# A change to a kernel

A Trainium2 kernel in raw Bass. Each change is traced through the code before it is run; then its result is given, and at the end why.

## The inputs

From the reference program:

~~~python
D_MODEL = 1024
BATCH = 1
SEQ = 512
DEPTH = 1
CHUNK = 64
Q_BLOCK = 128
EPS = 1e-6
SB_HEADS = 8
SB_HEAD_DIM = 64
SB_WIDTH = SB_HEADS * SB_HEAD_DIM
MLA_HEADS = 8
MLA_NOPE_DIM = 64
MLA_ROPE_DIM = 32
MLA_V_DIM = 64
MLA_Q_LORA = 384
MLA_KV_LORA = 256
MLA_QK_DIM = MLA_NOPE_DIM + MLA_ROPE_DIM
MLA_WIDTH = MLA_HEADS * MLA_V_DIM
ROPE_THETA = 10000.0
N_BRANCH = 2
IN_SPLIT_SIZES = (SB_WIDTH, SB_WIDTH, SB_WIDTH, SB_WIDTH,
                  MLA_Q_LORA, MLA_KV_LORA, MLA_ROPE_DIM, MLA_WIDTH,
                  N_BRANCH * D_MODEL)
IN_COLS = sum(IN_SPLIT_SIZES)
DEPTH_2 = 2
N_MIXERS = 2
N_HEADS = 16
HEAD_DIM = D_MODEL // N_HEADS
CONV_WIDTH = 3
D_FF = 4 * D_MODEL
PLE_DIM = 256
N_ATTN = (DEPTH_2 + 1) // 2
N_CONV = DEPTH_2 // 2
RMS_EPS = 1e-6
NEG_INF = -1e30
_drawn_inputs = setup_inputs
def setup_inputs(seed=0):
    out = dict(first_inputs(seed))
    for name, value in second_inputs(seed + 1).items():
        if name != "x":
            out[name + "_2"] = value
    return out
def setup_inputs(seed=0):
    import zlib
    import numpy as np
    out = dict(_drawn_inputs(seed))
    spreads = {}
    factors = {'norm_in_g': 8.0, 'b_gate': 5.283, 'q_norm_g': 8.0, 'kv_norm_g': 8.0, 'norm_f_g': 4.138}
    for name, (base, spread) in spreads.items():
        noise = np.random.default_rng([zlib.crc32(name.encode()), seed]).standard_normal(out[name].shape)
        drawn = base * np.exp(spread * noise) if base else spread * noise
        out[name] = __import__('jax').numpy.asarray(drawn.astype(out[name].dtype))
    for name, factor in factors.items():
        out[name] = (out[name] * factor).astype(out[name].dtype)
    return out
~~~

## The kernel

This version passes the check below. Parts that the changes do not touch are left out, as marked.

~~~python
from contextlib import ExitStack
import concourse.bass as bass
import numpy as np
from concourse import mybir
F32 = mybir.dt.float32
F32R = mybir.dt.float32r
BF16 = mybir.dt.bfloat16
ALU = mybir.AluOpType
ACT = mybir.ActivationFunctionType
AX = mybir.AxisListType.X
P = 128
S = 512
D = 1024
KT = D // P
TT = S // P
HD = 64
# ... lines 17 to 19 left out
ROPE = 32
# ... lines 21 to 25 left out
MASKED = -float(2.0 ** 100)
SOFTPLUS_LINEAR = 20.0
UNIT = 2048
CONST_COLS = dict(ident=128, ones=128, sel=16, rope=S, strict=128, tri=128, negones=128, foxmask=128, sbmask=128,
                  mlarows=2 * S)
# ... lines 31 to 37 stand in the diff
    for name, n in CONST_COLS.items():
        out[name] = slice(at, at + n)
        at += n
    return out, at
def constants():
    cols, width = const_offsets()
    c = np.zeros((P, width), np.float32)
    row, col = np.arange(P)[:, None], np.arange(P)[None, :]
    c[:, cols["ident"]] = np.eye(P)
    c[:, cols["tri"]] = np.where(row >= col, -1.0, 0.0)
    c[:, cols["negones"]] = -1.0
    c[:, cols["ones"]] = 1.0
    c[:, cols["strict"]] = np.where(row < col, 1.0, 0.0)
    c[:, cols["sbmask"]] = np.where(row < col, 0.0, MASKED)
    c[:, cols["foxmask"]] = np.where(col <= row, 0.0, MASKED)
    token = np.arange(S)[None, :]
    tile, second = token // P == np.arange(TT)[:, None], token % P >= CHUNK
    c[0:TT, cols["mlarows"]] = np.concatenate([tile & ~second, np.where(tile & second, MASKED, 0.0)], axis=1)
    for h in range(FOX_HEADS):
        c[h, cols["sel"].start + h] = 1.0
        c[32 + h, cols["sel"].start + h] = 1.0
    half = ROPE // 2
    inv_freq = (np.float32(10000.0) ** (-np.arange(half, dtype=np.float32) / np.float32(half))).astype(np.float32)
    ang = np.arange(S, dtype=np.float32)[None, :] * inv_freq[:, None]
    cos, sin = np.cos(ang), np.sin(ang)
    c[0:64, cols["rope"]] = 1.0
    c[64:96, cols["rope"]] = np.concatenate([cos, cos])
    c[96:128, cols["rope"]] = np.concatenate([-sin, sin])
    return c
SB_Q, SB_K, SB_V, SB_GATE, C_Q = 0, 512, 1024, 1536, 2048
# ... lines 68 to 70 left out
UNIT_GROUPS = [
    ("sb_qk", 4, 2, 1), ("sb_v", 2, 4, 1), ("sb_gate", 2, 2, 1),
# ... lines 73 to 75 left out
    ("o_mla", 2, 4, 1), ("w_out", 4, 2, 1), ("fox_qk", 2, 2, 2), ("fox_v", 3, 4, 1),
    ("fox_qk_next", 5, 2, 2), ("fox_v_last", 1, 2, 1), ("fox_qk_last", 1, 2, 2),
    ("fox_out", 4, 2, 2),
    ("mlp0", 32, 2, 1), ("ple_gate0", 4, 2, 1),
    ("conv_in", 12, 2, 1), ("conv_out", 4, 2, 1),
    ("mlp1", 32, 2, 1), ("ple_gate1", 4, 2, 1),
]
EXTRA_TILES = {"sb_qk": 2 + KT, "fox_v": 1, "fox_out": 2, "mlp0": 4, "ple_gate0": 4, "conv_out": 2, "mlp1": 4,
               "ple_gate1": 4}
FILLERS = ("mlp0", "ple_gate0", "mlp1", "ple_gate1")
# ... lines 86 to 90 left out
        self.landed = []
# ... lines 92 to 105 left out
class Place:
    def __init__(self, tab, name, j, i=0, per=0, passes=1, ahead=0):
        assert per % 2 == 0
        self.tab, self.i, self.per, self.passes = tab, i, per, passes
        self.at = tab.first[name] + j + ahead
        self.slot = self.at % 2
        self.exists = self.at < tab.count
        self.u = self.at + per * i
    def column(self, column, v):
        step = 0
        if self.passes > 1 and self.per:
            step = column[v + self.per] - column[v]
            assert all(column[v + self.per * n] == column[v] + step * n for n in range(self.passes))
        return column[v] + step * self.i
    @property
    def landed(self):
        return self.column(self.tab.landed, self.at)
    @property
    def tile(self):
        return self.column(self.tab.tile, self.at)
    @property
    def bank(self):
        assert self.passes == 1 or not self.per or (self.tab.tile[self.at + self.per] - self.tab.tile[self.at]) % 4 == 0
        return self.tab.tile[self.at] % 4
    @property
    def freed(self):
        if self.at < 2:
            return None
        return self.tab.end[self.at - 2] if self.passes == 1 else self.column(self.tab.tile, self.at - 1)
# ... lines 135 to 137 left out
    def add(self, name, k=1):
        self.n[name] = self.n.get(name, 0) + k
        return self.n[name]
    def __getitem__(self, name):
        return self.n.get(name, 0)
def hybrid_block_kernel(nc, ins, out):
    tab = UnitTable()
    ccols, cwidth = const_offsets()
    ctx = ExitStack()
    with ctx:
        def sb(name, shape, dt=F32):
            return ctx.enter_context(nc.sbuf_tensor(name, shape, dt))
        def sem(name):
            return ctx.enter_context(nc.semaphore(name))
        raw = sb("raw_weights", [P, 2, UNIT])
        wsp = sb("split_weights", [P, 2, 2, UNIT], F32R)
        act_a = sb("act_a", [P, 2, KT, S], F32R)
# ... lines 155 to 167 left out
        tmp = sb("tmp", [P, 4, S])
# ... lines 169 to 177 left out
        banks = [ctx.enter_context(nc.psum_tensor(f"bank{i}", [P, S], F32)) for i in range(8)]
# ... lines 179 to 186 left out
        G_F, G_BGATE, G_Q, G_KV, G_IN = 120, 128, 144, 147, 149
        vec_raw = work[:, 8 * S:8 * S + 3 * P].rearrange("p (a n) -> p a n", a=3)
        def wt(i):
            return work[:, bass.ds(i * S, S)]
        X = 24
        def col(c):
# ... lines 193 to 205 stand in the diff
        const_split = sem("const_split")
        prologue_ready = sem("prologue_ready")
        stash_saved = sem("stash_saved")
        stash_back = sem("stash_back")
        sq_done = sem("sq_done")
# ... lines 211 to 216 left out
        x_ready = sem("x_ready")
        in_hi = sem("in_hi")
        in_ready = sem("in_ready")
# ... lines 220 to 257 left out
        for kind in ("sb", "mla", "fox"):
            ATT[kind] = {n: sem(f"{kind}_{n}") for n in (
# ... lines 260 to 269 left out
        conv_in = by_k(ins["w_conv_in_2"][0])
        def slot_of(s, k, n):
            return raw[:, s, 0:k * n].rearrange("p (k n) -> p k n", k=k)
        def first_bank(tile):
            return banks[4 + tile % 4]
# ... lines 275 to 290 left out
        DVE_FOX = "m0 m1 c0 c1 m2 y0 p0 m3 m4 p1 c2 s2 c3 p2 p3 m5 m6 m7 y1 p4 p5 g0 p6 p7 x0 x1 s3 g1"
        PE_NEAR = "z0 z1 z2 g0 g1 t0 t1 z3 g2 z4 t2 z5 g3 t3 z6 g4 t4 t5 v0 g5 z7 g6 g7 t6 t7 v1"
        ACT_NEAR = "y0 e0 e1 p0 p1 e2 w0 w1 e3 p2 p3 e4 e5 e6 p4 p5 y1 r0 e7 p6 p7 s2 r1"
        DVE_NEAR = "m0 m1 m2 m3 p0 y0 c0 c1 p1 p2 m4 m5 p3 m6 c2 p4 y1 m7 p5 g0 x0 x1 p6 p7 c3 s2 g1"
        PE_LAST = "z0 z1 z2 t0 z3 g0 t1 g1 t2 g2 t3 z4 z5 z6 g3 t4 z7 g4 v0 t5 g5 t6 t7 g6 v1"
        ACT_LAST = "o0 o1 e0 s1 p0 e1 y0 e2 o2 e3 p1 o3 w0 p2 y1 o4 p3 e4 o5 w1 e5 o6 e6 e7 p4 p5 r0 p6 p7 r1"
        DVE_LAST = "m0 o0 m1 m2 o1 p0 m3 s1 o2 y0 p1 o3 c0 p2 m4 o4 y1 p3 o5 m5 c1 m6 m7 c2 c3 p4 p5 o6 g0 p6 p7 g1"
        ACT_MLA_LAST = "e0 e1 y1 p0 e2 p1 w0 e3 p2 p3 w1 e4 e5 p4 o0 e6 p5 o1 e7 p6 r0 p7 o2 r1"
        DVE_MLA_LAST = "m0 m1 m2 m3 p0 p1 p2 m4 p3 m5 c0 c1 c2 y1 m6 p4 c3 m7 p5 o0 p6 g0 o1 p7 x0 x1 o2 g1"
# ... lines 300 to 309 left out
        def steps(order):
            return [(w[0], int(w[1:])) for w in order.split()]
        TILES = {"sb": dict(q=0, k=4, v=8, gate=12), "mla": dict(q=8, k=16, v=28, gate=24), "fox": dict(q=0, k=8, v=16)}
# ... lines 313 to 315 left out
        SCALE = {"sb": HD ** -0.5, "fox": HD ** -0.5, "mla": QK ** -0.5}
        def both_parts(hh, second):
            if hh:
                rows = act_b[:, :, 4:6, :]
                return rows[:, :, 0, :] if second == 2 else act_b[:, :, :, :].rearrange("p a k n -> p (a k) n")[:, 4:14:9, :]
# ... lines 321 to 325 left out
        def halves(hh):
            return slice(hh * HD, (hh + 1) * HD), slice((1 - hh) * HD, (2 - hh) * HD)
# ... lines 328 to 334 left out
        def projection_raw(following):
            at = 18 if following.startswith("mlp") else 8
            return work[:, at * S:(at + 2) * S]
        def projection(hl):
            return head_v[:, hl, :, :, :].rearrange("p a k n -> p (a k n)")
        def output_tile(kind, i):
            return wt(TILES[kind]["k"] + 2 * i if kind == "mla" else TILES[kind]["q"] + i)
# ... lines 342 to 352 stand in the diff
        BOTH = 5
        FIRST_UNITS = [(u, k) for k in range(BOTH) for u in (0, 1)] + [(u, k) for u in (0, 1) for k in range(BOTH, KT)]
        SUM_BEFORE = (1, KT - 2)
        SCALED = 4
        OUT_X, OUT_E, EG = 8, X, 16
        def token_major(at):
            return work[:, at * S:(at + KT) * S].rearrange("p (a n) -> p a n", a=TT)
        def valid(kt):
            return slice(kt * P, S)
        def stick_hi(act, A, h, r, offset):
# ... lines 363 to 368 left out
            nc.scalar.activation(act_b[:, 0, kt, valid(kt)], tmp[:, kt, valid(kt)], ACT.Copy).then_inc(A["part_hi"], 1)
        @block.sync
        def _(sp):
            def load(pl, dst, src, first=True):
                if first and pl.at >= 2:
                    sp.wait_ge(w_split, pl.u - 1)
                    sp.nop(nofuse=True)
                sp.dma_start(dst, src).then_inc(raw_landed[pl.slot], 16)
            def loop(name, passes, per, source, k=KT, n=256):
                with sp.Fori(0, passes) as i:
                    for j in range(per):
                        pl = Place(tab, name, j, i, per, passes)
                        load(pl, slot_of(pl.slot, k, n), source(i, j))
# ... lines 382 to 405 stand in the diff
                .then_inc(late_landed, 16)
            row = 0
            for name, n in (("norm_f_g", 8), ("b_gate", 16), ("q_norm_g", 3), ("kv_norm_g", 2)):
                v = ins[name] if name == "norm_f_g" else ins[name][0]
                sp.dma_start(vec_raw[row:row + n, 1, :], rows(v, n)).then_inc(late_landed, 16)
# ... lines 411 to 414 left out
            sp.dma_start(wf_raw[:, :].rearrange("p (k n) -> p k n", k=KT),
                         attn_in[:, :, 3 * D:3 * D + FOX_HEADS]).then_inc(late_landed, 16)
            with sp.Fori(1, 2) as i:
                for j in range(2):
                    pl = Place(tab, "sb_qk", j, i, 2, 2)
                    sp.wait_ge(w_split, pl.u - 1)
                    sp.nop(nofuse=True)
                    sp.dma_start(slot_of(pl.slot, KT, 256), w_in_cols(SB_Q)(i, j)).then_inc(raw_landed[pl.slot], 16)
            sp.wait_ge(in_ready, KT)
            sp.dma_start(x_stash, work[:, X * S:(X + KT) * S]).then_inc(stash_saved, 16)
            loop("sb_v", 1, 2, w_in_cols(SB_V))
            loop("sb_gate", 1, 2, w_in_cols(SB_GATE))
            loop("gate0", 2, 2, w_in_cols(GATES))
            for name, c in (("mla_gate", MLA_GATE), ("c_qkv", C_Q)):
                for j in range(2):
                    pl = Place(tab, name, j)
                    load(pl, slot_of(pl.slot, KT, 256), w_in[:, :, c + 256 * j:c + 256 * j + 256])
            pl = Place(tab, "c_rope", 0)
            load(pl, slot_of(pl.slot, KT, 160), w_in[:, :, C_Q + 512:MLA_GATE])
            o_sb = by_k(ins["w_o_sb"][0])
            for j in range(2):
                pl = Place(tab, "o_sb", j)
                load(pl, slot_of(pl.slot, 4, 512), o_sb[:, :, 512 * j:512 * j + 512])
# ... lines 438 to 447 left out
            for j in range(2):
                pl = Place(tab, "q_up", j)
                for h in range(4):
                    src = q_up[:, :, QK * (4 * j + h):QK * (4 * j + h + 1)]
                    dst = raw[:, pl.slot, 0:3 * 512].rearrange("p (k h n) -> p k h n", k=3, h=4)[:, :, h, :]
                    if h == 0:
                        load(pl, dst[:, :, 0:96], src)
                    else:
                        load(pl, dst[:, :, 0:96], src, first=False)
# ... lines 457 to 476 left out
            for j in range(4):
                if j == 2:
                    sp.wait_ge(ATT["mla"]["o_ready"], MLA_HEADS // 2)
                    sp.dma_start(work[:, X * S:(X + KT) * S], x_stash).then_inc(stash_back, 16)
# ... lines 481 to 524 left out
            def load_out(pl, j):
                for part in range(2):
                    rows = slice(4 * part, 4 * part + 4)
# ... lines 528 to 553 left out
            sp.wait_ge(x_ready, 2 * KT)
            load_projection("ple_gate0", 0, 1)
            embed_gate(0)
            sp.wait_ge(x_ready, 3 * KT)
            embedding(1)
            def conv_source(i, j):
                part, half = j % 3, j // 3
                return conv_in[:, :, bass.ds((D, 2 * D, 0)[part] + 512 * i + 256 * half, 256)]
            loop("conv_in", 2, 6, conv_source)
            conv_out = by_k(ins["w_conv_out_2"][0])
            loop("conv_out", 2, 2, lambda i, j: conv_out[:, :, bass.ds(512 * i + 256 * j, 256)])
            load_projection("mlp1", 1, 0)
            mlp(1)
            sp.wait_ge(x_ready, 5 * KT)
            load_projection("ple_gate1", 1, 1)
            embed_gate(1)
            for a in range(TT):
                for half in range(2):
                    cols = slice(half * D // 2, (half + 1) * D // 2)
                    sp.wait_ge(out_tile, 2 * a + half + 1)
                    sp.dma_start(out[0, a * P:(a + 1) * P, cols], token_major(OUT_X)[:, a, cols]).then_inc(out_saved, 16)
            sp.wait_ge(out_saved, 16 * 2 * TT)
        @block.tensor
        def _(pe):
            n = Steps()
            def weights(pl, hl, a, b):
                return wsp[:, pl.slot, hl, a:b]
# ... lines 581 to 585 left out
            def three(dst, w, a, first, last, done=None):
# ... lines 587 to 589 left out
                if done is not None:
                    mm.then_inc(done, 1)
            def unit(pl, k_tiles, width, m_tiles, x, ready=None, by_tile=False, start=0, whole=None, first_m=0):
                pe.wait_ge(w_split, pl.u + 1)
                end = whole or k_tiles
                order = [(k, m) for k in range(start, k_tiles) for m in range(first_m, m_tiles)]
                if by_tile:
                    order.sort(key=lambda km: km[1])
                for k, m in order:
                    if ready and m == 0:
                        pe.wait_ge(ready[0], ready[1] + k + 1)
                    if k == 0:
                        empty(pl.tile, m)
                    c = k * width + m * P
                    three(bank(pl, m)[:, :], [weights(pl, hl, c, c + P) for hl in (0, 1)],
# ... lines 605 to 619 stand in the diff
                            pe.wait_ge(in_ready, ready + k + 1)
                        first_tiles(pl, k)
            def first_tiles(pl, k):
                for m in range(2):
                    c = k * 256 + m * P
                    three(bank(pl, m)[:, :], [weights(pl, hl, c, c + P) for hl in (0, 1)],
                          [from_a(hl, k) for hl in (0, 1)], k == 0, k == KT - 1, tile_done if k == KT - 1 else None)
            def first_units(name, ready):
                units = [Place(tab, name, u) for u in (0, 1)]
                halved = HALVED[name]
                halves = n.add("halves", len(halved))
                for u, k in FIRST_UNITS:
# ... lines 632 to 634 left out
                    if k == 0 and u in halved:
                        pe.wait_ge(half_split, halves if u == 0 else halves - len(halved) + 1)
                    if k == (KT // 2 if u in halved else 0):
# ... lines 638 to 641 left out
                    if u == 0:
                        pe.wait_ge(in_ready, ready + k + 1)
                    first_tiles(pl, k)
            def beside(pl, share, read=None, ready=None, dst=banks[6:]):
                if share == 0:
                    pe.wait_ge(w_split, pl.u + 1)
                    pe.wait_ge(tile_read, pl.tile if read is None else read)
                if ready:
                    pe.wait_ge(ready, share + 1)
                for m in range(2):
                    c = share * 256 + m * P
                    three(dst[m][:, :], [weights(pl, hl, c, c + P) for hl in (0, 1)],
                          [from_a(hl, share) for hl in (0, 1)], share == 0, share == KT - 1,
                          tile_done if share == KT - 1 else None)
            def unit_tokens(pl, k_tiles, x, cols, rhs):
                pe.wait_ge(w_split, pl.u + 1)
                for a in range(TT):
                    empty(pl.tile, a)
                    for k in range(k_tiles):
                        three(bank(pl, a)[:, 0:cols], [x(hl, k)[:, a * P:(a + 1) * P] for hl in (0, 1)],
                              [rhs(hl, k) for hl in (0, 1)], k == 0, k == k_tiles - 1,
                              tile_done if k == k_tiles - 1 else None)
            def from_a(hl, k):
                return act_a[:, hl, k, :]
# ... lines 666 to 695 left out
            def turn_rstd():
                pe.wait_ge(rstd_ready, n["stat"])
                for a in range(TT):
                    mm = nc.tensor.matmul(banks[7][:, a:a + 1], rstd[0:1, a * P:(a + 1) * P], ones[0:1, 0:1],
                                          start=a == 0, stop=a == TT - 1)
# ... lines 701 to 719 stand in the diff
                    nc.tensor.transpose(first_bank(tile + 1 + KT)[:, 120:149], vec_raw[0:29, 1, :], ident[0:29, 0:29])\
                        .then_inc(tile_done, 1)
            opening_units("sb_qk", 0, turn_between)
            project("sb_qk", 2, from_a, first=1)
            turn_rstd()
# ... lines 725 to 733 left out
            with pe.Fori(0, SB_HEADS // 2) as i:
                for hh in range(2):
# ... lines 736 to 739 left out
                    for kt in reversed(range(TT)):
                        c = min(kt * P, S - 2 * P)
                        for part in (2, 3):
                            mm = nc.tensor.matmul(banks[kt][:, c:S], qk(part)[:, kt * P:(kt + 1) * P], qk(0)[:, c:S],
                                                  start=part == 2, stop=part == 3)
# ... lines 745 to 797 left out
            def softmax_attention(kind, heads):
                A = ATT[kind]
                def scores(i, s):
# ... lines 801 to 808 left out
                    cols = max((j + 1) * P, 2 * P)
                    dst = score_bank(s)[:, 0:cols]
                    def part(a, b, rows, first=False, last=False):
                        return nc.tensor.matmul(dst, qk(a)[0:rows, j * P:(j + 1) * P], qk(b)[0:rows, 0:cols],
                                                start=first, stop=last)
                    if kind == "mla":
                        part(0, 2, QK + TT, first=True)
                        part(0, 3, QK)
                        part(1, 2, QK, last=True).then_inc(A["scores"], 1)
# ... lines 818 to 853 left out
                def beside_values(pl, share):
# ... lines 855 to 857 left out
                    a, half = divmod(share, 2)
# ... lines 859 to 892 left out
            def mixer_out(name, layer, x, ready):
                def turn_p():
                    pe.wait_ge(p_landed, 16 * (layer + 1))
                    for k in range(2):
# ... lines 897 to 900 left out
                        tr.then_inc(tile_done, 1)
# ... lines 902 to 918 left out
            def embed_project(following, layer):
# ... lines 920 to 922 left out
                pe.wait_ge(proj_split, FILLERS.index(following) + 1)
# ... lines 924 to 949 left out
            def embed_gate(layer):
# ... lines 951 to 959 left out
                def turn_x(tiles):
                    for _ in range(tiles):
                        turn_out(X + next(x_tiles))
# ... lines 963 to 989 left out
            def token_statistics(before_last):
# ... lines 991 to 993 left out
                for part, squares in enumerate((ssum[:, :], sq[:, done % 2, :], sq[:, (done - 1) % 2, :])):
                    if part == 2:
                        before_last()
                    if part:
                        pe.wait_ge(sq_done, done - 2 + part)
                    for a in range(TT):
                        mm = nc.tensor.matmul(banks[7][:, a:a + 1], squares[:, a * P:(a + 1) * P], ones[:, 0:1],
                                              start=part == 0 and a == 0, stop=part == 2 and a == TT - 1)
# ... lines 1002 to 1005 left out
            first_units("conv_in", n.add("in", KT) - KT)
            for j in range(2, 12):
                unit(Place(tab, "conv_in", j), KT, 256, 2, from_a)
# ... lines 1009 to 1012 left out
        def _(act):
# ... lines 1014 to 1016 left out
            def split(pl):
                if not pl.exists:
                    return
                act.wait_ge(raw_landed[pl.slot], pl.landed)
                if pl.freed is not None:
                    act.wait_ge(tile_done, pl.freed)
                nc.scalar.activation(wsp[:, pl.slot, 0, :], raw[:, pl.slot, :], ACT.Copy)\
                    .then_inc(w_hi, 1)
            def split_share(pl, share, begun):
                if share == 0:
                    act.wait_ge(raw_landed[pl.slot], pl.landed)
                    act.wait_ge(tile_done, pl.freed)
                cols = slice(share * UNIT // 2, (share + 1) * UNIT // 2)
                nc.scalar.activation(wsp[:, pl.slot, 0, cols], raw[:, pl.slot, cols], ACT.Copy)\
                    .then_inc(w_hi if share else begun, 1)
            def split_half(name, j, half):
                pl = Place(tab, name, j)
                cols = slice(half * UNIT // 2, (half + 1) * UNIT // 2)
                if name == "sb_qk" and half == 0:
                    act.wait_ge(half_landed[pl.slot], 16)
                else:
                    act.wait_ge(raw_landed[pl.slot], pl.landed)
                if pl.freed is not None:
                    act.wait_ge(tile_done, pl.freed)
                nc.scalar.activation(wsp[:, pl.slot, 0, cols], raw[:, pl.slot, cols], ACT.Copy)\
                    .then_inc(w_hi if half else half_hi, 1)
            def ahead(name, j, i=0, per=0, passes=1):
                split(Place(tab, name, j, i, per, passes, ahead=1))
            def square(src, k, parity):
                if not isinstance(k, int) or k >= 2:
                    act.wait_ge(sq_added, n["added"] + k - 1)
                nc.scalar.activation(sq[:, parity, :], src, ACT.Square).then_inc(sq_done, 1)
            def squared(tiles, last=False):
                n.add("added", tiles - last)
                n.add("squares", tiles)
            def norm_input(gain, order, following=None, meanwhile=None):
# ... lines 1053 to 1062 stand in the diff
                        square(wt(X + k), k, (n["squares"] + k) % 2)
                    elif what == "v":
                        split_half(following, k, 0)
                    elif what == "w":
                        if k in HALVED[following]:
                            split_half(following, k, 1)
                    elif meanwhile:
# ... lines 1070 to 1077 stand in the diff
                act.wait_ge(ln_done, n["stat"])
                nc.scalar.activation(dst, dst, ACT.Exp, scale=-0.5).then_inc(rstd_ready, 1)
            def squares_of(name, tiles_at, following=None, split_before=-1):
                for j in range(4):
                    if j == 2 and following in FILLERS:
                        split_projection(following)
                    if split_before > 0 and j == 0:
                        ahead(name, 1)
                    elif j > split_before:
                        ahead(name, j)
                    pl = Place(tab, name, j)
                    for m in range(2):
                        act.wait_ge(tile_read, pl.tile + m + 1)
                        k = 2 * j + m
                        square(wt(tiles_at + k), k, (n["squares"] + k) % 2)
# ... lines 1093 to 1101 stand in the diff
                ahead("sb_qk", j)
            for j in range(2):
                ahead("sb_v", j)
            def stage(kind, i, hh, first=False, copies=False):
                A = ATT[kind]
# ... lines 1107 to 1110 left out
                scale = SCALE[kind]
                own, other = (slice(0, QK), None) if kind == "mla" else halves(hh)
                nc.scalar.activation(qk(0)[own, :], q, ACT.Copy, scale=scale).then_inc(A["stage_hi"], 1)
                nc.scalar.activation(qk(2)[own, :], k, ACT.Copy).then_inc(A["stage_hi"], 1)
                if kind == "sb":
                    nc.scalar.activation(qk(2)[other, :], k, ACT.Copy).then_inc(A["stage_hi"], 1)
                    stage_values(kind, i, hh, A["stage_hi"], first)
                if copies:
                    nc.scalar.activation(qk(0)[other, :], q, ACT.Copy, scale=scale).then_inc(halves_copied[hh], 8)
                    nc.scalar.activation(qk(3)[other, :], k, ACT.Copy).then_inc(halves_copied[hh], 8)
            def stage_values(kind, i, hh, hi_done, first=False):
                if not first:
                    act.wait_ge(ATT[kind]["out"], FREE + 2 * i + hh - 1)
                nc.scalar.activation(head_v[:, hh, 0, :, 0:HD], head_values(kind, i, hh), ACT.Copy).then_inc(hi_done, 1)
# ... lines 1125 to 1164 left out
            def output_hi(kind, k):
# ... lines 1166 to 1169 left out
                nc.scalar.activation(out_parts(kind, 0, k), output_tile(kind, k), ACT.Copy).then_inc(ATT[kind]["o_hi"], 1)
# ... lines 1171 to 1180 left out
            def latent_hi(k):
                act.wait_ge(c_normed, k + 1)
                dst = act_b[:, 0, k, :] if k < 3 else head_qk[:, k - 3, :]
                nc.scalar.activation(dst, wt(LATENTS[k]), ACT.Copy).then_inc(c_hi, 1)
# ... lines 1185 to 1205 left out
            for m in range(TT + MLA_HEADS):
                act.wait_ge(tile_done, pl.tile + m + 1)
# ... lines 1208 to 1212 left out
                nc.scalar.activation(dst, src, ACT.Copy).then_inc(tile_read, 1)
# ... lines 1214 to 1219 left out
            def softmax_attention(kind, heads):
# ... lines 1221 to 1226 left out
                def invert_sums(i, hh):
# ... lines 1228 to 1231 left out
                    nc.scalar.activation(sum_inverse(hh), sum_inverse(hh), ACT.Exp, scale=-1.0).then_inc(A["sum_inverse"], 1)
                def turned_hi(i, s):
# ... lines 1234 to 1238 left out
                    nc.scalar.activation(act_b[:, 0, 0:j + 1, j * P:(j + 1) * P], src, ACT.Copy).then_inc(A["pt_hi"], 1)
# ... lines 1240 to 1277 left out
            for k in range(KT):
# ... lines 1279 to 1281 left out
                nc.scalar.activation(act_a[:, 0, k, :], wt(Y_SB + k), ACT.Copy).then_inc(merged_hi, 1)
# ... lines 1283 to 1294 left out
            nc.scalar.activation(decay_hi[:, :], tmp[0:FOX_HEADS, 2, :], ACT.Copy).then_inc(forget_log, 1)
# ... lines 1296 to 1303 left out
            def split_projection(following):
                f = FILLERS.index(following)
                act.wait_ge(proj_landed, 16 * (f + 1))
                if f:
                    act.wait_ge(tile_done, tab.extra[FILLERS[f - 1]] + 4)
                nc.scalar.activation(projection(0), projection_raw(following), ACT.Copy).then_inc(proj_hi, 1)
            def embed_out(following, j, m):
                tile = tab.extra[following] + m
                act.wait_ge(tile_done, tile + 1)
                nc.scalar.activation(wt(4 * j + m), banks[tile % 4][:, :], ACT.Copy).then_inc(tile_read, 1)
            def mixer_end(name, layer):
                for k in range(2):
                    act.wait_ge(tile_read, tab.extra[name] + k + 1)
                    nc.scalar.activation(head_qk[:, k, :], tmp[:, k, :], ACT.Copy).then_inc(p_split, 1)
# ... lines 1318 to 1359 left out
            def embed_gate(layer):
# ... lines 1361 to 1418 left out
                nc.scalar.activation(rstd_tok[:, :], rstd_tok[:, :], ACT.Exp, scale=-0.5).then_inc(rstd_ready, 1)
# ... lines 1420 to 1423 left out
            for j in range(12):
# ... lines 1425 to 1429 left out
                if j % 3 == 2:
                    for m in range(2):
                        k = 2 * (j // 3) + m
                        act.wait_ge(conv_y, k + 1)
                        nc.scalar.activation(act_b[:, 0, k, :], tmp[:, 2 + m, :], ACT.Copy).then_inc(conv_hi, 1)
# ... lines 1435 to 1438 left out
        def _(dve):
# ... lines 1440 to 1450 left out
            def split_share(pl, share, begun):
# ... lines 1452 to 1455 left out
                cols = slice(share * UNIT // 4, (share + 1) * UNIT // 4)
# ... lines 1457 to 1460 left out
            def split_half(name, j, half):
                pl = Place(tab, name, j)
                cols = slice(half * UNIT // 2, (half + 1) * UNIT // 2)
                dve.wait_ge(*((w_hi, pl.u + 1) if half else (half_hi, n.add("halves"))))
                V.tensor_tensor(wsp[:, pl.slot, 1, cols], raw[:, pl.slot, cols], wsp[:, pl.slot, 0, cols].bitcast(F32),
                                ALU.subtract).then_inc(w_split if half else half_split, 1)
# ... lines 1467 to 1471 left out
            def done(pl, m=0):
                dve.wait_ge(tile_done, pl.tile + m + 1)
# ... lines 1474 to 1478 left out
            def low(dst, src, hi, sem_, scale=None):
                if scale is None:
                    V.tensor_tensor(dst, src, hi.bitcast(F32), ALU.subtract).then_inc(sem_, 1)
                else:
                    V.scalar_tensor_tensor(out=dst, in0=src, scalar=scale, in1=hi.bitcast(F32), op0=ALU.mult,
                                           op1=ALU.subtract).then_inc(sem_, 1)
            def input_lo(k, gain):
                dve.wait_ge(in_hi, n["in"] + k + 1)
                low(act_a[:, 1, k, :], wt(X + k), act_a[:, 0, k, :], in_ready, col(gain + k))
            def add_normed(tiles_at, gain, next_gain, following):
                wait_rstd()
                def scale(k):
                    V.scalar_tensor_tensor(out=banks[SCALED + k % 2][:, :], in0=wt(tiles_at + k), scalar=col(gain + k),
                                           in1=banks[7][:, :], op0=ALU.mult, op1=ALU.mult).then_inc(out_scaled, 1)
                def add(k):
                    dve.wait_ge(out_scaled, n["scaled"] + k + 1)
                    V.tensor_tensor(wt(X + k), banks[SCALED + k % 2][:, :], wt(X + k), ALU.add).then_inc(x_ready, 1)
                for what, k in steps(NORM_ORDER):
                    if what == "l":
                        input_lo(k, next_gain)
                    elif what != "w":
                        {"m": scale, "a": add}[what](k)
                    elif k in HALVED[following]:
                        split_half(following, k, 1)
# ... lines 1503 to 1520 left out
                    c = at * S + a * width + 256 * j
                    V.tensor_scalar(work[:, bass.ds(c + 256 * per * i, 256)], done(pl, a)[:, 0:256],
                                    rstd_tok[:, a:a + 1], None, ALU.mult).then_inc(tile_read, 1)
            def turned_rstd():
# ... lines 1525 to 1530 stand in the diff
                V.memset(free_mark[:, mark:mark + 1], 0.0).then_inc(ATT[kind][what], FREE)
            tile = tab.extra["sb_qk"]
            dve.wait_ge(tile_done, tile + 1)
            V.tensor_copy(gains[:, G_IN:G_IN + 8], first_bank(tile)[:, 0:8]).then_inc(tile_read, 1)
# ... lines 1535 to 1545 stand in the diff
            dve.wait_ge(tile_done, tile + KT + 1)
            V.tensor_copy(gains[:, 0:149], first_bank(tile + KT)[:, 0:149]).then_inc(tile_read, 1)
            dve.wait_ge(late_landed, 16 * LATE_LOADS)
            for dst, src in ((identb[:, :], ident), (trir[:, :], rest["tri"]), (negonesr[:, :], rest["negones"]),
                             (maskb[:, 0, :], rest["foxmask"]), (maskb[:, 1, :], rest["sbmask"]),
# ... lines 1551 to 1555 left out
            low(wf_flat[:, 1, :], wf_raw[:, :], wf_flat[:, 0, :], const_split)
            third_after_norm("sb_qk")
            wait_rstd()
            pl = Place(tab, "sb_qk", 0)
            for m in range(2):
                scaled(wt(m), pl, m)
            pl = Place(tab, "sb_qk", 1)
            for m in range(2):
                scaled(wt(2 + m), pl, m)
            project("sb_qk", 2, 0, first=1)
# ... lines 1566 to 1571 left out
            def stage(kind, i, hh):
# ... lines 1573 to 1576 left out
                own, other = (slice(0, QK), None) if kind == "mla" else halves(hh)
# ... lines 1578 to 1580 left out
                low(q_lo, q, qk(0)[own, :], A["staged"], SCALE[kind])
                dve.wait_ge(A["stage_hi"], before + 2)
                low(k_lo, k, qk(2)[own, :], A["staged"])
                if kind == "sb":
                    values_lo(kind, i, hh, A["stage_hi"], before + HI_STEPS[kind], A["staged"])
            def values_lo(kind, i, hh, hi_done, count, lo_done):
                dve.wait_ge(hi_done, count)
                low(head_v[:, hh, 1, :, 0:HD], head_values(kind, i, hh), head_v[:, hh, 0, :, 0:HD], lo_done)
            def rest_halves(part, value, which):
                for hh in range(2):
                    V.memset(qk_parts("sb", hh)(part)[halves(hh)[which], :].bitcast(F32), value)
# ... lines 1592 to 1607 left out
            def beside_out(dst, pl, m):
                dve.wait_ge(tile_done, pl.tile + m + 1)
                V.tensor_tensor(dst, banks[6 + m][:, :], rstd[:, :], ALU.mult).then_inc(tile_read, 1)
            def gather(kind, i, hh):
                A = ATT[kind]
                dve.wait_ge(A["out"], FREE + 2 * i + hh + 1)
                rows = slice(hh * HD, (hh + 1) * HD)
# ... lines 1615 to 1622 left out
                else:
                    V.tensor_tensor(dst, src, wt(TILES[kind]["gate"] + i)[rows, :], ALU.mult).then_inc(A["gathered"], 1)
# ... lines 1625 to 1711 left out
            for j in range(2):
# ... lines 1713 to 1715 left out
                for m in range(4):
                    dst = wt(TILES["mla"]["q"] + 4 * j + m)
                    bank, part = done(pl, m), tmp[64:96, m % 2, :]
# ... lines 1719 to 1721 left out
                    V.tensor_tensor(part, bank[96:128, :], rope[96:128, :], ALU.mult).then_inc(tile_read, 1)
                    if j == 1 and m == 0:
                        ahead("q_up", 1)
            def softmax_attention(kind, heads):
# ... lines 1726 to 1742 left out
                def values_beside_out(here, m):
                    dve.wait_ge(tile_done, here.tile + m + 1)
# ... lines 1745 to 1816 left out
            for what, k in steps(FINAL_ORDER):
                if what == "m":
                    V.scalar_tensor_tensor(out=wt(X + k), in0=wt(X + k), scalar=col(G_F + k), in1=banks[7][:, :],
                                           op0=ALU.mult, op1=ALU.mult).then_inc(x_ready, 1)
                elif what == "l":
                    dve.wait_ge(x_ready, k + 1)
# ... lines 1823 to 1833 left out
            dve.wait_ge(tile_done, tile + 1)
# ... lines 1835 to 1858 left out
            def split_projection(following):
                dve.wait_ge(proj_hi, FILLERS.index(following) + 1)
                low(projection(1), projection_raw(following), projection(0), proj_split)
            def mixer_end(name, layer):
                tile = tab.extra[name]
                for k in range(2):
                    dve.wait_ge(tile_done, tile + k + 1)
# ... lines 1866 to 1870 left out
                for j in range(4):
# ... lines 1872 to 1876 left out
                    for m in range(2):
                        if layer == 0 and j == 0:
                            dve.wait_ge(tile_done, pl.tile + m + 1)
# ... lines 1880 to 1928 left out
            def embed_gate(layer):
                name = f"ple_gate{layer}"
                for j in range(4):
# ... lines 1932 to 1941 left out
                    for m in range(2):
# ... lines 1943 to 1947 left out
                        if layer == 1:
                            dve.wait_ge(gated, KT + k + 1)
                            V.tensor_scalar(wt(EG + k), wt(k), col(G_NORM2 + 48 + 40 + k), None, ALU.mult).then_inc(gained, 1)
# ... lines 1951 to 1968 left out
            for j in range(12):
# ... lines 1970 to 1975 left out
                part, pair = j % 3, j // 3
# ... lines 1977 to 2016 left out
        def _(pool):
# ... lines 2018 to 2024 left out
                def add(k, parity):
                    pool.wait_ge(sq_done, done + k + 1)
                    nc.gpsimd.tensor_tensor(ssum[:, :], ssum[:, :], sq[:, parity, :], ALU.add).then_inc(sq_added, 1)
                    pool.wait_ge(sq_added, added + k + 1)
# ... lines 2029 to 2050 left out
            for h in range(MLA_HEADS):
                pl = Place(tab, "q_up", h // 4)
                q, part = wt(TILES["mla"]["q"] + h)[64:96, :], tmp[64:96, h % 2, :]
                pool.wait_ge(q_scaled, h + 1)
                pool.wait_ge(tile_read, pl.tile + h % 4 + 1)
                nc.gpsimd.tensor_tensor(q, q, part, ALU.add).then_inc(q_rotated, 1)
# ... lines 2057 to 2083 left out
~~~

## The check

Each version is built for the chip and then run in the instruction-level simulator with its race detector on. The run must end, and the outputs must be finite and agree with the reference within bounds. A version can fail by a data race, a semaphore race, a deadlock, NaN or inf, wrong values, a read of memory that it has not written, or a refusal by the build. The simulator fills memory that was never written with NaN and refuses most reads of bytes that still belong to an earlier tile.

## Change 1, to the kernel above

~~~diff
--- before.py
+++ after.py
@@ -31,7 +31,7 @@
 KEPT = 128 + 128 + 16 + S + 128
 CONST_LOADS = 2
 LATE_LOADS = 10
-X_CHUNKS = 4
+X_CHUNKS = (0, 1, 2, 3, 4, 6, 8)
 CONST_SPLITS = 8
 def const_offsets():
     at, out = 0, {}
@@ -193,13 +193,15 @@
             return gains[:, bass.ds(c, 1)]
         const_landed = sem("const_landed")
         late_landed = sem("late_landed")
-        x_landed = [sem(f"x_landed{i}") for i in range(X_CHUNKS)]
+        x_landed = [sem(f"x_landed{i}") for i in range(len(X_CHUNKS) - 1)]
         raw_landed = [sem("raw_landed0"), sem("raw_landed1")]
         half_landed = [sem("half_landed0"), sem("half_landed1")]
         w_hi = sem("w_hi")
         w_split = sem("w_split")
         half_hi = sem("half_hi")
         half_split = sem("half_split")
+        quarter_hi = sem("quarter_hi")
+        quarter_split = sem("quarter_split")
         out_scaled = sem("out_scaled")
         tile_done = sem("tile_done")
         tile_read = sem("tile_read")
@@ -342,11 +344,12 @@
         UPPER = (6, 7, 4, 5)
         def out_parts(kind, hl, k):
             return act_a[:, hl, k, :] if kind == "fox" else act_b[:, hl, UPPER[k], :]
-        FIRST_ORDER = "v0 h0 h1 v1 q0 q1 h2 h3 w0 q2 q3 h4 w1 h5 q4 h6 q5 h7 q6 q7"
-        FIRST_LO_ORDER = "e0 e1 v0 l0 l1 e2 e3 l2 l3 v1 e4 e5 w0 l4 e6 l5 w1 e7 l6 l7"
+        FIRST_ORDER = "h0 u0 h1 u1 h2 h3 v1 q0 q1 w0 q2 h4 h5 q3 h6 h7 w1 q4 q5 q6 q7"
+        FIRST_LO_ORDER = "l0 u0 l1 u1 e0 l2 e1 l3 v1 e2 e3 w0 l4 e4 l5 e5 l6 e6 l7 e7 w1"
+        WARM = tmp[:, 0, 0:2 * P]
         FOX_ORDER = "h0 h1 q0 h2 w1 q1 h3 q2 h4 q3 h5 q4 h6 q5 h7 q6 q7"
         HI_ORDER = "e0 h0 e1 e2 h1 e3 q0 h2 q1 w1 h3 q2 q3 h4 q4 h5 q5 h6 q6 h7 q7"
-        HALVED = {"sb_qk": (0, 1), "fox_qk": (1,), "mlp0": (1,), "ple_gate0": (1,), "conv_in": (1,), "mlp1": (1,),
+        HALVED = {"sb_qk": (1,), "fox_qk": (1,), "mlp0": (1,), "ple_gate0": (1,), "conv_in": (1,), "mlp1": (1,),
                   "ple_gate1": (1,)}
         NORM_ORDER = "m0 a0 m1 l0 a1 m2 l1 a2 m3 l2 a3 w1 m4 l3 a4 m5 l4 a5 m6 l5 a6 m7 l6 a7 l7"
         FINAL_ORDER = "m0 m1 l0 m2 l1 m3 l2 w1 m4 l3 m5 l4 m6 l5 m7 l6 l7"
@@ -382,24 +385,27 @@
             x_in = ins["x"][0].rearrange("(a p) n -> p a n", p=P)
             x_raw = work[:, 0:TT * D].rearrange("p (a n) -> p a n", a=TT)
             def load_x(c):
-                cols = slice(c * D // X_CHUNKS, (c + 1) * D // X_CHUNKS)
+                cols = slice(X_CHUNKS[c] * P, X_CHUNKS[c + 1] * P)
                 sp.dma_start(x_raw[:, :, cols], x_in[:, :, cols]).then_inc(x_landed[c], 16)
             at = ccols["ident"]
             sp.dma_start(consts[:, at], ins["consts"][:, at]).then_inc(const_landed, 16)
             def rows(v, n):
                 return v.rearrange("(k p) -> k p", p=P)[0:n, :]
             sp.dma_start(vec_raw[0:8, 2, :], rows(ins["norm_in_g"][0], 8)).then_inc(const_landed, 16)
-            load_x(0)
             def w_in_cols(c):
                 return lambda i, j: w_in[:, :, bass.ds(c + 512 * i + 256 * j, 256)]
-            half_rows = [slice(half * KT // 2, (half + 1) * KT // 2) for half in range(2)]
+            def load_rows(j, rows):
+                sp.dma_start(slot_of(j, KT, 256)[:, rows, :], w_in_cols(SB_Q)(0, j)[:, rows, :]).then_inc(half_landed[j], 16)
+            for quarter in range(2):
+                load_x(quarter)
+                load_rows(0, slice(2 * quarter, 2 * quarter + 2))
+            load_x(2)
+            load_x(3)
+            load_rows(1, slice(0, KT // 2))
             for j in range(2):
-                sp.dma_start(slot_of(j, KT, 256)[:, half_rows[0], :], w_in_cols(SB_Q)(0, j)[:, half_rows[0], :])\
-                    .then_inc(half_landed[j], 16)
-            load_x(1)
-            for j in range(2):
-                load(Place(tab, "sb_qk", j), slot_of(j, KT, 256)[:, half_rows[1], :], w_in_cols(SB_Q)(0, j)[:, half_rows[1], :])
-                load_x(2 + j)
+                load_x(4 + j)
+                upper = slice(KT // 2, KT)
+                load(Place(tab, "sb_qk", j), slot_of(j, KT, 256)[:, upper, :], w_in_cols(SB_Q)(0, j)[:, upper, :])
             sp.dma_start(vec_raw[0:96, 0, :], ins["norm_g_2"].rearrange("l n (k p) -> (l n k) p", p=P))\
                 .then_inc(late_landed, 16)
             sp.dma_start(vec_raw[96:120, 0, :], ins["conv_w_2"][0].rearrange("j (k p) -> (j k) p", p=P))\
@@ -605,15 +611,16 @@
                           [x(hl, k) for hl in (0, 1)], k == 0, k == end - 1, tile_done if k == end - 1 else None)
             def opening_units(name, ready, between):
                 a, b = (Place(tab, name, u) for u in (0, 1))
-                halved = HALVED[name]
-                halves = n.add("halves", len(halved))
+                halves = n.add("halves", len(HALVED[name]))
                 for part, (pl, half) in enumerate(((a, 0), (b, 0), (a, 1), (b, 1))):
-                    between(part)
-                    if part in halved:
-                        pe.wait_ge(half_split, halves - len(halved) + part + 1)
-                    elif not half or part - 2 in halved:
+                    if part == 1:
+                        pe.wait_ge(half_split, halves)
+                    elif half:
                         pe.wait_ge(w_split, pl.u + 1)
                     for k in range(half * KT // 2, (half + 1) * KT // 2):
+                        between(part, k)
+                        if part == 0 and k % 2 == 0:
+                            pe.wait_ge(quarter_split, k // 2 + 1)
                         if part == 3 and k == KT // 2 + 1:
                             statistics(KT)
                         if pl is a:
@@ -701,19 +708,33 @@
                 mm.then_inc(rstd_turned, 1)
                 n.add("turned")
             tile = tab.extra["sb_qk"]
+            def keep_busy(times):
+                for _ in range(times):
+                    nc.tensor.matmul(banks[3][:, 0:2 * P], WARM[:, 0:P], WARM, start=True, stop=True)
+            pe.wait_ge(prologue_ready, 1)
+            keep_busy(6)
             pe.wait_ge(const_landed, 16 * CONST_LOADS)
             nc.tensor.transpose(first_bank(tile)[:, 0:8], vec_raw[0:8, 2, :], ident[0:8, 0:8]).then_inc(tile_done, 1)
             def turn_x(tiles):
                 for k in tiles:
-                    pe.wait_ge(x_landed[k * X_CHUNKS // KT], 16)
+                    pe.wait_ge(x_landed[sum(k >= c for c in X_CHUNKS) - 1], 16)
                     empty(tile + 1 + k)
                     for a in range(TT):
                         tr = nc.tensor.transpose(first_bank(tile + 1 + k)[:, a * P:(a + 1) * P],
                                                  work[:, a * D + k * P:a * D + (k + 1) * P], ident)
                     tr.then_inc(tile_done, 1)
-            def turn_between(part):
-                turn_x((range(0, 4), range(4, KT), (), ())[part])
-                if part == 2:
+            def turn_between(part, k):
+                if part == 0 and k == 0:
+                    keep_busy(1)
+                    turn_x((0,))
+                    keep_busy(4)
+                    turn_x((1,))
+                    keep_busy(2)
+                elif part == 0 and k == 1:
+                    turn_x((2, 3))
+                elif part == 1 and k == 0:
+                    turn_x(range(4, KT))
+                elif part == 2 and k == KT // 2:
                     pe.wait_ge(late_landed, 16 * LATE_LOADS)
                     empty(tile + 1 + KT)
                     nc.tensor.transpose(first_bank(tile + 1 + KT)[:, 0:120], vec_raw[0:120, 0, :], ident[0:120, 0:120])
@@ -1053,10 +1074,7 @@
                 base, x0 = n["in"], n["x"]
                 for what, k in steps(order):
                     if what == "h":
-                        if order is FIRST_ORDER:
-                            act.wait_ge(tile_read, 1 + k + 1)
-                        else:
-                            act.wait_ge(x_ready, x0 + k + 1)
+                        act.wait_ge(x_ready, x0 + k + 1)
                         nc.scalar.activation(act_a[:, 0, k, :], wt(X + k), ACT.Copy, scale=col(gain + k))\
                             .then_inc(in_hi, 1)
                     elif what == "q":
@@ -1070,8 +1088,25 @@
                         meanwhile(k)
                 n.add("in", KT)
                 squared(KT)
-                if order is not FIRST_ORDER:
-                    n.add("x", KT)
+                n.add("x", KT)
+            def first_input():
+                for what, k in steps(FIRST_ORDER):
+                    if what == "h":
+                        act.wait_ge(tile_done, 1 + k + 1)
+                        act.wait_ge(tile_read, 1)
+                        nc.scalar.activation(act_a[:, 0, k, :], first_bank(1 + k)[:, :], ACT.Copy, scale=col(G_IN + k))\
+                            .then_inc(in_hi, 1)
+                    elif what == "q":
+                        act.wait_ge(tile_read, 1 + k + 1)
+                        square(wt(X + k), k, k % 2)
+                    elif what == "u":
+                        act.wait_ge(half_landed[0], 16 * (k + 1))
+                        cols = slice(k * UNIT // 4, (k + 1) * UNIT // 4)
+                        nc.scalar.activation(wsp[:, 0, 0, cols], raw[:, 0, cols], ACT.Copy).then_inc(quarter_hi, 1)
+                    else:
+                        split_half("sb_qk", k, "vw".index(what))
+                n.add("in", KT)
+                squared(KT)
             def make_rstd(dst, width):
                 act.wait_ge(stat_done, n.add("stat"))
                 nc.scalar.activation(dst, banks[7][:, :], ACT.Ln, bias=eps[:, :], scale=1.0 / width).then_inc(ln_done, 1)
@@ -1093,9 +1128,8 @@
                 squared(KT, last=True)
                 split_half(following, 1, 0)
             table("natural_log_exp_and_others")
-            act.wait_ge(prologue_ready, 1)
-            act.wait_ge(tile_read, 1)
-            norm_input(G_IN, FIRST_ORDER, following="sb_qk")
+            act.wait_ge(prologue_ready, 2)
+            first_input()
             ahead("sb_qk", 1)
             make_rstd(rstd[:, :], D)
             for j in range(2, 4):
@@ -1525,6 +1559,7 @@
                 dve.wait_ge(rstd_turned, n.add("turned"))
                 V.tensor_copy(rstd_tok[:, :], banks[7][:, 0:TT]).then_inc(rstd_tok_ready, 1)
                 dve.wait_ge(rstd_tok_ready, n["turned"])
+            V.memset(WARM, 0.0).then_inc(prologue_ready, 1)
             V.memset(eps[:, :], EPS).then_inc(prologue_ready, 1)
             marks = [(kind, what) for kind in ATT for what in STARTS_FREE[kind]]
             for mark, (kind, what) in enumerate(marks):
@@ -1535,11 +1570,14 @@
             tile += 1
             for what, k in steps(FIRST_LO_ORDER):
                 if what == "e":
-                    dve.wait_ge(tile_done, tile + k + 1)
                     V.tensor_copy(wt(X + k), first_bank(tile + k)[:, :]).then_inc(tile_read, 1)
                 elif what == "l":
-                    dve.wait_ge(tile_read, tile + k + 1)
-                    input_lo(k, G_IN)
+                    dve.wait_ge(in_hi, k + 1)
+                    low(act_a[:, 1, k, :], first_bank(tile + k)[:, :], act_a[:, 0, k, :], in_ready, col(G_IN + k))
+                elif what == "u":
+                    dve.wait_ge(quarter_hi, k + 1)
+                    cols = slice(k * UNIT // 4, (k + 1) * UNIT // 4)
+                    low(wsp[:, 0, 1, cols], raw[:, 0, cols], wsp[:, 0, 0, cols], quarter_split)
                 else:
                     split_half("sb_qk", k, "vw".index(what))
             n.add("in", KT)
~~~

### Trace

1. Hunks in order.
 - `X_CHUNKS` becomes a tuple of six chunks with six `x_landed` semaphores. `quarter_hi` and `quarter_split` are added.
 - `FIRST_ORDER` and `FIRST_LO_ORDER` are rewritten. `WARM` aliases `tmp[:, 0, 0:256]`. `HALVED["sb_qk"]` becomes `(1,)`.
 - SP: the lower half of unit 0 is loaded as two quarters, both on `half_landed[0]`. Unit 1 keeps one half load.
 - PE: `opening_units` waits on `quarter_split`. `keep_busy` writes `banks[3][:, 0:256]`. The x transposes are spread over parts.
 - ACT: `norm_input` loses its first-order case, and the new `first_input` reads PSUM. ACT waits `prologue_ready` 2.
 - DVE: memset of `WARM`. `e` drops its wait, and `l` reads PSUM.

2. Chunks. For k=0..3, `sum(k >= c) - 1` gives 0..3. k=4 and 5 give 4, and k=6 and 7 give 5. Columns are c*128, so chunk 4 is 512:768 and chunk 5 is 768:1024. Loads issue 0, 1, 2, 3, 4, 5, each with its own semaphore. The indexing agrees.

3. `WARM`. DVE's `V.memset(WARM, 0.0).then_inc(prologue_ready, 1)` comes first and eps comes second. PE waits 1 and ACT waits 2, and both printed increments are on one in-order engine. The operands are fp32 SBUF, [128,128] and [128,256], and the output is 256 columns of one bank: legal. Is `tmp` written by a late load before PE has read it? The tensor behind `rest` is in left-out lines, so nothing is concluded; the printed writes of `tmp` come much later.

4. Bank 3. With ten extra tiles (0..9), unit 0 begins at tile 10, so banks 2 and 3. All `keep_busy` calls run in the prologue or at part 0, k=0, before `first_tiles(pl, 0)`, which starts with `k == 0` as start and so clears the bits. One engine, in program order: no partial sum is lost.

5. PSUM readers. x tile k lies in bank 4+(k+1)%4. ACT `h` waits `tile_done` k+2. DVE `l` waits `in_hi` k+1, after ACT's read of that bank. Does `e` without its wait race? In `l0 u0 l1 u1 e0 l2 e1 l3 v1 e2 e3 w0 l4 e4 ... l7 e7 w1` every e_k follows l_k, so it is behind that `in_hi` wait and thus behind the transpose. x4 reuses bank 5 and needs tile 1 read by e0, which follows h0 and l0. The middle trip x6 reuses bank 7 after e2. ACT and DVE never read one bank together here.

6. Statistics also use bank 7, last holding x6. They come in part 3, after `pe.wait_ge(w_split, 2)`. The second `w_split` comes from DVE's `w1`, which follows e7. That closes the conflict.

7. `e7` now comes after `l7`, yet SP stashes x after `sp.wait_ge(in_ready, KT)`. Eight `in_ready` increments do not cover e7's write of `wt(X + 7)`. Before that, however, SP loads units 2 and 3 with `sp.wait_ge(w_split, pl.u - 1)`, values 1 and 2. The value 2 is `w1`, after e7 on DVE, so the stash is ordered.

8. Deadlock walk.
 - PE turns x0 and x1. ACT does h0, then u0, h1, u1. DVE does l0, u0, l1, u1. PE k=0 needs `quarter_split` 1 and `in_ready` 1, and both arrive.
 - PE then turns x2 and x3, and h2, h3, v1 follow. DVE's v1 waits `half_hi` 1, and the counter n["halves"] is 1 on both DVE and PE.
 - PE part 1 takes `half_split` 1, then turns x4..x7 as e0..e3 free their banks. Between h3 and h4, ACT needs e0..e2 for q0..q2, and DVE reaches e3 without h4.
 - At the end, h7 needs x7, which needs e3. ACT's w1 feeds DVE's last w1. Part 2 takes `w_split` 1 and part 3 takes 2. No cycle shows.

9. Square bookkeeping. `first_input` uses parity k%2 and `n["added"]`=0, and q waits `tile_read` k+2, so its source is written. "x" is not advanced for the first norm, as before. `gains` is guarded by `act.wait_ge(tile_read, 1)`.

10. Operands. `low` has one PSUM input, a column scalar and an SBUF input: legal for VectorE. Quarter width is 2048/4=512, which is two k rows of 256 and matches `slice(2 * quarter, 2 * quarter + 2)`.

11. Quarter loads. SP issues `load_x(0)`, `load_rows(0, 0:2)`, `load_x(1)`, `load_rows(0, 2:4)` with no wait between them. Both row loads end in `.then_inc(half_landed[j], 16)` with j=0, so two transfers are in flight on one semaphore. ACT's u0 does `act.wait_ge(half_landed[0], 16 * (k + 1))`, which is 16 at k=0. Must those 16 be the first transfer's? The Trainium skill's DMA page says each transfer's engines finish independently, each adding its part, and that a wait for the first 16 can pass early when a second transfer in flight shares the semaphore; one semaphore per in-flight slot is needed. Same-queue issue does not hold the second transfer's increments back until all of the first's have landed. For example, 12 increments from quarter 0 and 4 from quarter 1 meet 16 while part of `raw[:, 0, 0:512]` is still missing.

12. Does something else order them? u0 is preceded only by h0, which waits on `x_landed[0]`, `const_landed` through PE, and `tile_read`. None covers `load_rows`. SP has no wait before the second quarter. The u1 wait for 32 is the full sum and is sound; the wait for 16 is not.

13. Comparison with the other shared semaphores. `const_landed` is waited at 16*2 and `late_landed` at 16*10, both totals. `raw_landed` is reissued for a later unit only after `w_split`. `x_landed` has one semaphore per chunk. `half_landed[0]` at 16 is the only printed partial wait over two unordered transfers.

14. Weighing: the banks, the stash and the order strings close. What remains is the wait for 16 on `half_landed[0]`, which increments of either quarter load can meet. It holds whatever the timing of the other engines and is met at ACT's second step. The data hazard on `raw` is its consequence. The forecast is a semaphore race reported on `half_landed0`.

Verdict before the run: it fails with a semaphore race (chance of passing: 14 in 100).

### Result

The version failed with a semaphore race.

~~~text
SemaphoreRace: Activation (I-8662) waits for semaphore $110 half_landed0 >= 16, which can be met by SP (I-55) (incremented it to 16) and also by SP (I-57) (incremented it to 32): on hardware the wait may pass after either.
~~~

## Trying a fix

Steps 11 and 12 found it: Activation I-8662 is u0's wait for `half_landed0` >= 16, and SP I-55 and I-57 are the two quarter loads. Each quarter needs its own semaphore, waited at 16, keeping both loads in flight; `half_landed[1]` belongs to unit 1.

~~~diff
--- before.py
+++ after.py
@@ -197,4 +197,5 @@
         raw_landed = [sem("raw_landed0"), sem("raw_landed1")]
         half_landed = [sem("half_landed0"), sem("half_landed1")]
+        quarter_landed = [half_landed[0], sem("quarter_landed1")]
         w_hi = sem("w_hi")
         w_split = sem("w_split")
@@ -395,12 +396,12 @@
             def w_in_cols(c):
                 return lambda i, j: w_in[:, :, bass.ds(c + 512 * i + 256 * j, 256)]
-            def load_rows(j, rows):
-                sp.dma_start(slot_of(j, KT, 256)[:, rows, :], w_in_cols(SB_Q)(0, j)[:, rows, :]).then_inc(half_landed[j], 16)
+            def load_rows(j, rows, landed):
+                sp.dma_start(slot_of(j, KT, 256)[:, rows, :], w_in_cols(SB_Q)(0, j)[:, rows, :]).then_inc(landed, 16)
             for quarter in range(2):
                 load_x(quarter)
-                load_rows(0, slice(2 * quarter, 2 * quarter + 2))
+                load_rows(0, slice(2 * quarter, 2 * quarter + 2), quarter_landed[quarter])
             load_x(2)
             load_x(3)
-            load_rows(1, slice(0, KT // 2))
+            load_rows(1, slice(0, KT // 2), half_landed[1])
             for j in range(2):
                 load_x(4 + j)
@@ -1101,5 +1102,5 @@
                         square(wt(X + k), k, k % 2)
                     elif what == "u":
-                        act.wait_ge(half_landed[0], 16 * (k + 1))
+                        act.wait_ge(quarter_landed[k], 16)
                         cols = slice(k * UNIT // 4, (k + 1) * UNIT // 4)
                         nc.scalar.activation(wsp[:, 0, 0, cols], raw[:, 0, cols], ACT.Copy).then_inc(quarter_hi, 1)
~~~

Each quarter wait now counts all 16 increments of exactly one transfer, so u0 and u1 read only landed columns, and v1 still waits for unit 1's own load. One semaphore more is allocated. The larger risk is a hidden second fault: `WARM` aliases `tmp`, whose early use may lie in left-out lines, and e7 reaches the stash only through `w_split`. The printed orders otherwise close, so a pass is likelier than not. Chance of passing: 77 in 100.

The patched version passed the check.

The pass confirms that no semaphore race or data race is reported once each quarter load has its own semaphore; the patched version was not run on a chip. The patch cures the fault: each wait for 16 takes the full count of one transfer. Both quarter loads stay in flight and no part of the change is given up; the cost is one more semaphore. The forecast's doubt about `tmp` rested on left-out lines, and the check reported nothing there.

## Why change 1 failed

The deciding rule is in the Trainium skill's DMA page: up to 16 engines finish independently, completion is not FIFO per issuing engine, and a wait that is meant for the first of two DMAs in flight can be met early when both increment one semaphore. Before the change the lower half of unit 0 was one transfer, so 16 was the full sum of `half_landed[0]`.

On a chip the outputs could be wrong (not run). The DMA page reports stale data measured on trn2 from two DMAs sharing one semaphore. Here ACT could copy unlanded bytes of `raw[:, 0, 0:512]` into `wsp` and give wrong products.

The trace in hindsight. Step 11 decided it, with step 12 excluding any other order and step 13 comparing the remaining semaphores. The 12 + 4 example sums to 16 and is possible, since each of up to 16 engines adds its own part.

Recounted: chunks, tiles, banks, the `half_split` value 1, the `w_split` values 1 and 2 and the 512-column quarter agree with the code.

Step 3 left the late use of `tmp` open because `rest` is not printed. Step 4's ten extra tiles rest partly on left-out table code, though `EXTRA_TILES` gives 2 + KT. The patched version keeps the PSUM reads, bank 3 writes and order strings, so those passed the check there; it does not prove them on a chip.

To carry over. When two or more DMAs can be in flight together, as when one load is divided into pieces that are waited for separately, check that each has its own semaphore, or that the wait is for the sum of all of them. One semaphore can also serve if the later DMA is issued only after the wait for the earlier one or after the earlier one's full count has arrived.
